# A change to a kernel

A Trainium2 kernel in Tile. Each change is traced through the code before it is run; then its result is given, and at the end why.

## The inputs

From the reference program:

~~~python
D_MODEL = 1024
BATCH = 1
SEQ = 256
DEPTH = 1
CHUNK = 64
Q_BLOCK = 128
EPS = 1e-6
MLSTM_HEADS = 4
MLSTM_HD = D_MODEL // MLSTM_HEADS
MLSTM_W = MLSTM_HEADS * MLSTM_HD
CONV_K = 4
DIFF_HEADS = 8
DIFF_HD = D_MODEL // (2 * DIFF_HEADS)
DIFF_W = DIFF_HEADS * 2 * DIFF_HD
RET_HEADS = 4
RET_HD = D_MODEL // RET_HEADS
RET_W = RET_HEADS * RET_HD
FFN_HIDDEN = -(-8 * D_MODEL // (3 * 256)) * 256
IN_SIZES = (MLSTM_W, MLSTM_W, MLSTM_W, MLSTM_W, MLSTM_HEADS, MLSTM_HEADS,
            DIFF_W, DIFF_W, DIFF_W,
            RET_W, RET_W, RET_W, RET_W,
            3 * D_MODEL)
N_IN = sum(IN_SIZES)
DEPTH_2 = 2
GRID_W = 64
CTX_LEN = 256
N_MIXERS = 2
N_A = (DEPTH_2 + 1) // 2
N_B = DEPTH_2 // 2
D_MIX = D_MODEL
CHUNK_2 = 128
CM_GROUPS = 8
CM_GROUP_DIM = D_MIX // CM_GROUPS
SSM_GROUP = 16
SSM_GROUPS = D_MIX // SSM_GROUP
SSM_STATE = 64
PEER_HEADS = 8
PEER_KEYS = 128
PEER_EXPERTS = PEER_KEYS * PEER_KEYS
PEER_TOPK = 16
PEER_DKEY = 512
PEER_DHALF = PEER_DKEY // 2
def setup_inputs(seed=0):
    out = dict(first_inputs(seed))
    for name, value in second_inputs(seed + 1).items():
        if name != "x":
            out[name + "_2"] = value
    return out
def setup_inputs(seed=0):
    import zlib
    import numpy as np
    out = dict(_drawn_inputs(seed))
    spreads = {}
    factors = {'ctx_2': 64.0,
     'c_ctx_2': 64.0,
     'ada_b_2': 4.336,
     'norm1_g_2': 8.0,
     'norm2_g_2': 8.0,
     'final_g_2': 7.388,
     'cm_ln_g_2': 8.0,
     'cm_ln_b_2': 8.0,
     'cm_b_s_2': 8.0,
     'ssm_lam_re_2': 64.0,
     'ssm_lam_im_2': 44.328,
     'ssm_log_step_2': 56.384,
     'ssm_b_re_2': 64.0,
     'ssm_b_im_2': 64.0,
     'ssm_c_re_2': 64.0,
     'ssm_c_im_2': 64.0,
     'peer_w_q_2': 5.151,
     'peer_keys_2': 5.132,
     'peer_u_2': 5.716,
     'peer_v_2': 5.097}
    for name, (base, spread) in spreads.items():
        noise = np.random.default_rng([zlib.crc32(name.encode()), seed]).standard_normal(out[name].shape)
        drawn = base * np.exp(spread * noise) if base else spread * noise
        out[name] = __import__('jax').numpy.asarray(drawn.astype(out[name].dtype))
    for name, factor in factors.items():
        out[name] = (out[name] * factor).astype(out[name].dtype)
    return out
~~~

## The kernel

This version passes the check below. Parts that the changes do not touch are left out, as marked.

~~~python
import math
from contextlib import ExitStack
import numpy as np
import concourse.bass as bass
import concourse.tile as tile
from concourse import bacc, mybir
from concourse._compat import with_exitstack
from concourse.bass_utils import run_bass_kernel_spmd
F32 = mybir.dt.float32
F32R = mybir.dt.float32r
I32 = mybir.dt.int32
U32 = mybir.dt.uint32
# ... lines 13 to 15 left out
P = 128
S = 256
D = 1024
KD = 8
NT = 2
EPS = 1e-6
BIG = 3.0e38
FH = 22
# ... lines 24 to 29 stand in the diff
    def __init__(self, c, src, n, size=4096):
        self.per = n // 2
        self.tiles = []
        self.n = 2048 // self.per
        for h in range(2):
# ... lines 35 to 37 left out
            t = c.wp.tile([P, 2048], F32, tag="w", name="w")
            c.nc.sync.dma_start(t[:, : hi - lo], src[:, lo:hi])
# ... lines 40 to 50 left out
        self.I = I
# ... lines 52 to 54 left out
        self.lo_pool = 0.0
    def clone(self, **pools):
        c = Ctx(self.tc, self.I, {})
        c.__dict__.update(self.__dict__)
        c.__dict__.update(pools)
        return c
    def low(self):
        return self.tc.high_priority(-LOW)
    def ps(self, pool=None):
        return (pool or self.psum).tile([P, 512], F32, tag="b", name="psb")
    def w(self, src, n, size=4096):
        return Weights(self, src, n, size)
    def half(self):
        return self.tmp.tile([P, 512], F32, tag="half", name="half")
    def setup(self):
        nc, I, pers = self.nc, self.I, self.pers
# ... lines 71 to 74 left out
        self.ident = load("ident", [P, P])
        self.adab = load("ada_b_t", [P, 2, 48])
        self.ng = load("norm_g_t", [P, 2, 2, KD])
        cv = load("cvec", [P, KD, 2])
        self.sc = pers.tile([P, KD, 2], F32, name="sc")
# ... lines 80 to 82 left out
    def evac(self, out, in_, scale=None, bias=None, eng=None):
        nc = self.nc
        if eng is None:
            self.flip ^= 1
            eng = "a" if self.flip else "v"
        if eng == "a":
            if scale is None and bias is None:
                nc.scalar.copy(out, in_)
            elif bias is None:
                nc.scalar.mul(out, in_, scale)
            else:
                nc.scalar.activation(out, in_, AF.Identity, bias=bias, scale=1.0 if scale is None else scale)
        else:
            if scale is None and bias is None:
                nc.vector.tensor_copy(out, in_)
            elif bias is None:
                nc.vector.tensor_scalar(out, in_, scale, None, ALU.mult)
            elif scale is None:
                nc.vector.tensor_scalar(out, in_, bias, None, ALU.add)
            else:
                nc.vector.tensor_scalar(out, in_, scale, bias, ALU.mult, ALU.add)
# ... lines 104 to 119 left out
    def transpose_tok(self, src, dst, scale=None, bias=None, eng=None):
# ... lines 121 to 148 left out
    def norm_feat(self, src, scale, bias, put, perm=False):
        nc = self.nc
        r = self.rstd(self.sumsq([[src[:, t, cc * 512 : (cc + 1) * 512] for cc in range(2)] for t in range(NT)]), D, NT)
        for t in range(NT):
            for cc in range(2):
                xh = self.rows_scaled(src, r, t, cc)
                ps = self.ps()
                for b in range(4):
                    nc.tensor.transpose(ps[:, b * P : (b + 1) * P], xh[:, b * P : (b + 1) * P], self.ident)
                full = self.half().rearrange("p (b s) -> p b s", b=4)
                for b in range(4):
                    k = 4 * cc + b
                    o, i = full[:, b, :], ps[:, b * P : (b + 1) * P]
                    if perm:
                        o = o.rearrange("p (a j) -> p a j", a=4)
                        i = i.rearrange("p (j a) -> p a j", a=4)
                    self.evac(o, i, scale=scale[:, k : k + 1], bias=None if bias is None else bias[:, k : k + 1])
                put(t, cc, full)
    def norm_h3(self, pool, src, scale, bias=None, perm=False):
        hh, hl = (pool.tile([P, KD, S], F32R, tag=f"hs{j}", name=f"hs{j}") for j in range(2))
        def put(t, cc, full):
            o = (slice(None), slice(4 * cc, 4 * cc + 4), slice(t * P, (t + 1) * P))
            self.nc.scalar.copy(hh[o], full)
            self.nc.vector.tensor_tensor(hl[o], full, hh[o].bitcast(F32), ALU.subtract)
        self.norm_feat(src, scale, bias, put, perm)
        return hh, hl
    def transpose_h3(self, pool, src, tags, scale=None):
# ... lines 176 to 194 left out
    def split(self, src, pool=None, tag="sp", n=1024, bufs=SPLB):
# ... lines 196 to 201 left out
        eng = nc.vector
# ... lines 203 to 207 left out
    def mm_tok(self, ps, w, hT, t):
        for k in range(KD):
            self.nc.tensor.matmul(ps, hT[:, k, t * P : (t + 1) * P], w[k], start=k == 0, stop=k == KD - 1)
    def mm3_tok(self, w, h3, pool=None):
        hh, hl = h3
        mm = self.nc.tensor.matmul
        outs = [self.ps(pool) for _ in range(NT)]
# ... lines 215 to 238 left out
def first_block(c, x):
    nc, I = c.nc, c.I
    tc = c.tc
    with ExitStack() as ctx:
        b1 = ctx.enter_context(tc.tile_pool(name="b1", bufs=1))
        g = b1.tile([P, 4, KD], F32, name="gains")
        nc.scalar.dma_start(g, I["norm_gains_t"])
        h3 = c.norm_h3(b1, x, g[:, 0, :])
# ... lines 247 to 285 left out
        with tc.tile_pool(name="ml", bufs=1) as ml:
# ... lines 287 to 320 left out
            gt = ml.tile([P, NT, 2, 4], F32, name="gt")
# ... lines 322 to 344 left out
            den = ml.tile([P, NT, 4], F32, name="den")
# ... lines 346 to 391 left out
        with tc.tile_pool(name="rt", bufs=1) as rt:
# ... lines 393 to 433 left out
        with ExitStack() as dctx:
# ... lines 435 to 441 left out
            with tc.tile_pool(name="lm", bufs=1) as lm:
                lmb = lm.tile([P, 4, 64], F32, name="lmb")
                nc.scalar.dma_start(lmb, I["diff_lambda"].partition_broadcast(P))
                pr = lm.tile([P, 2, 64], F32, name="pr")
# ... lines 446 to 514 left out
        ob = ctx.enter_context(tc.tile_pool(name="ob", bufs=1))
        gb = ob.tile([P, 2, D], F32, name="gb")
        for j in range(2):
            nc.scalar.dma_start(gb[:, j, :], I["norm_gains"][2 * j + 1 : 2 * j + 2, :].partition_broadcast(P))
        def add_norm(acc, j):
            r = c.rstd(c.sumsq(acc), D, NT)
            for t in range(NT):
                for cc in range(2):
                    cs = slice(cc * 512, (cc + 1) * 512)
                    tt = c.half()
                    nc.vector.scalar_tensor_tensor(tt, acc[t][cc], r[:, t : t + 1], gb[:, j, cs], ALU.mult, ALU.mult)
                    nc.vector.tensor_tensor(x[:, t, cs], x[:, t, cs], tt, ALU.add)
        y3 = c.transpose_h3(b1, y, ("hs0", "hs1"))
        acc = [[None, None], [None, None]]
        for cc in range(2):
            outs = c.mm3_tok(c.w(I["w_out_t"][cc], KD), y3)
            for t in range(NT):
                acc[t][cc] = outs[t]
        add_norm(acc, 0)
        h3 = c.norm_h3(b1, x, g[:, 2, :])
        acc = [[c.ps() for _ in range(2)] for _ in range(NT)]
        fh = {}
        SKEW = 1
        with tc.tile_pool(name="ff", bufs=1) as fp:
            for i in range(FH + SKEW):
# ... lines 540 to 546 stand in the diff
                    nc.scalar.activation(sl, ps[:, :S], AF.Silu)
                    nc.vector.tensor_tensor(sl, sl, ps[:, S : 2 * S], ALU.mult)
                    fh[i] = c.split(sl, fp, "fs", S, SKEW + 2)
                f = i - SKEW
# ... lines 551 to 557 left out
def acc_mm(c, acc, a3, b3, first, last):
    for t in range(NT):
        ts_ = slice(t * P, (t + 1) * P)
# ... lines 561 to 566 left out
def modulation(c, layer, pool):
    nc, I = c.nc, c.I
    modT = pool.tile([P, 48, 2], F32, tag="modT", name="modT", bufs=2)
    for ch in range(12):
        wt = c.w(I["ada_w_t"][layer, ch], KD)
        ps = c.ps()
        for k in range(KD):
            nc.tensor.matmul(ps[:2, :], c.sc[:, k, :], wt[k], start=k == 0, stop=k == KD - 1)
        row = c.half()[:2, :]
        c.evac(row, ps[:2, :])
        pt = c.ps()
        for b in range(4):
            nc.tensor.transpose(pt[:, b * 2 : b * 2 + 2], row[:, b * P : (b + 1) * P], c.ident[:2, :2])
        ab = c.adab[:, layer, ch * 4 : ch * 4 + 4].unsqueeze(2).to_broadcast([P, 4, 2])
        nc.vector.tensor_tensor(
            modT[:, ch * 4 : ch * 4 + 4, :], pt[:, :8].rearrange("p (b j) -> p b j", b=4), ab, ALU.add
        )
    return modT
def norm_scale(c, modT, j, which, gain):
    a = c.pers.tile([P, KD], F32, tag="nscale", name="nscale", bufs=4)
    i = 1 if which == 0 else 4
    c.nc.vector.scalar_tensor_tensor(a, modT[:, i * 8 : i * 8 + 8, j], 1.0, gain, ALU.add, ALU.mult)
    i -= 1
    return a, modT[:, i * 8 : i * 8 + 8, j]
def gate_bcast(c, modT, j, which, pool, tag="gate"):
    nc = c.nc
    i = 2 if which == 0 else 5
    g = pool.tile([P, D], F32, tag=tag, name="gate", bufs=1)
    for half in range(2):
        ps = c.ps()
        for b in range(4):
            col = modT[:, i * 8 + half * 4 + b, j : j + 1].to_broadcast([P, P])
            nc.tensor.matmul(ps[:, b * P : (b + 1) * P], col, c.ident, start=True, stop=True)
        c.evac(g[:, half * 512 : (half + 1) * 512], ps)
    return g
def gated_add(c, x, gate, t, cc, val):
    nc = c.nc
    cs = slice(cc * 512, (cc + 1) * 512)
    tt = c.half()
    nc.vector.tensor_tensor(tt, val, gate[:, cs], ALU.mult)
    nc.vector.tensor_tensor(x[:, t, cs], x[:, t, cs], tt, ALU.add)
def chunk_mixer(c, hp, h3, x, gate):
    nc, I = c.nc, c.I
    with c.tc.tile_pool(name="cm", bufs=1) as cm:
# ... lines 611 to 652 left out
        for cc in range(2):
# ... lines 654 to 656 left out
def fuse_keys(c, layer, pool):
    nc, I = c.nc, c.I
    md = c.dram.tile([4, P, 4096], F32, name=f"wqk{layer}")
    for h in range(8):
        wt = c.w(I["wq_t"][layer, h], 2)
        dst = md[h // 2].rearrange("p (k j m) -> p k j m", k=KD, j=4)
        for a in range(2):
            ks = pool.tile([P, 2, P], F32, tag="ks", name="ks", bufs=2)
            nc.sync.dma_start(ks, I["keys_t"][layer, h, :, a])
            st = pool.tile([P, KD, P], F32, tag="mst", name="mst", bufs=1)
            wv = wt[a].rearrange("p (t d) -> p t d", t=2)
            for k4 in range(2):
                ps = c.ps()
                for b in range(4):
                    k = 4 * k4 + b
                    for kt in range(2):
                        nc.tensor.matmul(
                            ps[:, b * P : (b + 1) * P], wv[:, kt, k * P : (k + 1) * P], ks[:, kt, :],
                            start=kt == 0, stop=kt == 1,
                        )
                nc.scalar.copy(st[:, 4 * k4 : 4 * k4 + 4, :], ps.rearrange("p (b m) -> p b m", b=4))
            nc.scalar.dma_start(dst[:, :, 2 * (h % 2) + a, :], st)
    return md
def peer_route(c, md, h3, pool):
    nc, I = c.nc, c.I
    ids = pool.tile([P, NT, P], F32, tag="pids", name="pids")
    gts = pool.tile([P, NT, P], F32, tag="pgts", name="pgts")
    with c.tc.tile_pool(name="rt", bufs=1) as rp:
        v16 = rp.tile([P, 2, NT, 8, 16], F32, name="v16")
        i16 = rp.tile([P, 2, NT, 8, 16], U32, name="i16")
        for hp in range(4):
# ... lines 688 to 700 left out
        for dst, src in ((cand, va), (cid, fi)):
# ... lines 702 to 712 left out
        ti = rp.tile([P, NT * 8, 16], U32, name="ti")
# ... lines 714 to 729 left out
        sm = rp.tile([P, NT * 8], F32, name="gsum")
        nc.vector.tensor_reduce(sm, gv, AX.X, ALU.add)
        nc.vector.reciprocal(sm, sm)
        nc.vector.tensor_tensor(gv, gv, sm.unsqueeze(2).to_broadcast([P, NT * 8, 16]), ALU.mult)
    return ids, gts
# ... lines 735 to 740 left out
    nc.vector.max(v[:, 8:16], s2[:, :n])
    nc.vector.max_index(i[:, 8:16], v[:, 8:16], s2[:, :n])
def peer_sparse(c, h, idx, gts, x, gate, sp):
# ... lines 744 to 750 stand in the diff
        return gt
    for t in range(NT):
        acc = sp.tile([P, D], F32, tag="pacc", name="pacc")
        nc.vector.memset(acc, 0.0)
        for hd in range(8):
            hs = slice(hd * 16, hd * 16 + 16)
            for s in range(hd * 16, hd * 16 + 16):
                gt = gather(I["peer_u_rows"], t, s)
                nc.vector.tensor_tensor_reduce(
                    out=gt, in0=gt, in1=h[:, t, :], scale=1.0, scalar=0.0, op0=ALU.mult, op1=ALU.add,
                    accum_out=act[:, t, s : s + 1],
                )
            nc.scalar.activation(act[:, t, hs], act[:, t, hs], AF.Gelu_apprx_tanh)
            nc.vector.tensor_tensor(act[:, t, hs], act[:, t, hs], gts[:, t, hs], ALU.mult)
            for s in range(hd * 16, hd * 16 + 16):
                gt = gather(I["peer_v_rows"], t, s)
                nc.vector.scalar_tensor_tensor(acc, gt, act[:, t, s : s + 1], acc, ALU.mult, ALU.add)
        g = gate(sp, "gat_g")
        for cc in range(2):
            gated_add(c, x, g, t, cc, acc[:, cc * 512 : (cc + 1) * 512])
GQ = 8
NQ = P // GQ
RES = 2
NB = 16
def peer_dense(c, layer, h3, md, x, gate, hp, between=None, ahead=0):
    nc, I = c.nc, c.I
    tc = c.tc
    with ExitStack() as ctx:
# ... lines 779 to 783 left out
        sl = pg.tile([P, 3, S], F32, name="slots")
        with tc.tile_pool(name="pi", bufs=1) as pi:
            ids, gts = peer_route(c, md, h3, pi)
            with tc.tile_pool(name="pk", bufs=1) as pk:
# ... lines 788 to 800 left out
        with tc.tile_pool(name="pr", bufs=1) as pr:
            for nb in range(NB):
                stg = pr.tile([P, NQ - RES, GQ, 16], F32, tag="gstg", name="gstg", bufs=2)
                for n4 in range(4):
# ... lines 805 to 811 left out
                    for i in range(4):
                        n = n0 + i
                        o1 = pr.tile([P, P], F32, tag="o1", name="o1", bufs=6)
                        eng = nc.gpsimd if n % 8 in POOL1 else nc.vector
                        eng.tensor_scalar(o1, c.iota128, sl[:, 0, n : n + 1], sl[:, 2, n : n + 1], ALU.is_equal, ALU.mult)
                        nc.tensor.matmul(ps[:, i * P : (i + 1) * P], o2[:, i, :], o1, start=True, stop=True)
                    ns = slice(n4 * 4, n4 * 4 + 4)
                    pv = ps.rearrange("p (n q k) -> p q k n", n=4, q=NQ)
                    for q in range(RES):
                        nc.scalar.copy(gq[q][:, nb, :, ns], pv[:, q])
                    nc.scalar.copy(
                        stg.rearrange("p q k n -> p (q k) n")[:, :, ns],
# ... lines 824 to 831 stand in the diff
        wsp = {}
        A = {}
        G = {}
        def up(k):
# ... lines 836 to 842 stand in the diff
            A[k] = w
        def mid(k):
            q = k // GQ
# ... lines 846 to 872 left out
TWO_PI = 2.0 * math.pi
CW1 = 6.28125
CW2 = 0.0019350051879882812
CW3 = TWO_PI - CW1 - CW2
LN2_HI = 0.693145751953125
LN2_LO = math.log(2.0) - LN2_HI
# ... lines 879 to 885 stand in the diff
    md = c.dram.tile([NS, P, NP * 512], F32, name="ssm_m")
# ... lines 887 to 1062 stand in the diff
    uv = uT.rearrange("p t (q j) -> p t q j", q=32)
    for q in range(pairs.start // NP, pairs.stop // NP):
        m = c.w(md[q], 2, NP * 512).tiles[0].rearrange("p (a j m) -> p a j m", a=NP, j=4)
        for p2 in range(NP // 2):
            ps = c.ps()
            for a in range(2):
                for j in range(4):
                    c.nc.tensor.matmul(
                        ps[:, (a * 4 + j) * 64 : (a * 4 + j + 1) * 64], m[:, p2 * 2 + a, j, :],
                        uv[:, :, q * NP + p2 * 2 + a, :], start=True, stop=True,
                    )
            pr = q * NP + p2 * 2 - pairs.start
            c.evac(Sx[:, pr : pr + 2].rearrange("p a d r j -> p (a d r j)"), ps, eng="a")
# ... lines 1076 to 1082 left out
def ssm_scan_x(c, mats, Sx, H):
    nc = c.nc
    A1, A2 = mats[0], mats[1]
    for i in range(63):
        t1 = c.sm.tile([P, 32, 2, 2], F32, tag="st1", name="st1", bufs=2)
        t2 = c.sm.tile([P, 32, 2, 2], F32, tag="st2", name="st2", bufs=2)
# ... lines 1089 to 1092 left out
def ssm_scan_ctx(c, pool, mats, Sx, last, pairs):
    nc = c.nc
    n = pairs.stop - pairs.start
    A1, A2 = mats[0][:, pairs], mats[1][:, pairs]
    cur = None
    for i in range(64):
# ... lines 1099 to 1102 left out
        else:
            t1 = pool.tile([P, n, 2, 2], F32, tag="st1", name="st1", bufs=2)
            t2 = pool.tile([P, n, 2, 2], F32, tag="st2", name="st2", bufs=2)
            nc.vector.tensor_tensor(t1, A1, cur, ALU.mult)
            nc.vector.tensor_tensor(t2, A2, _view(cur, 1, [[4, n], [2, 2], [-1, 2]]), ALU.mult)
            nc.vector.tensor_tensor(t1, t1, s, ALU.add)
            nc.vector.tensor_tensor(out, t1, t2, ALU.add)
        cur = out
    nc.vector.tensor_copy(last[:, pairs], cur)
def ssm_ctx(c, mats, modT, ctx, last, pool):
    nc, I = c.nc, c.I
    a, b = norm_scale(c, modT, 1, 0, c.ng[:, 1, 0, :])
    hT = pool.tile([P, KD, S], F32, tag="big", name="chT")
    c.norm_feat(
        ctx, a, b, lambda t, cc, f: c.evac(hT[:, 4 * cc : 4 * cc + 4, t * P : (t + 1) * P], f, eng="a"), perm=True
    )
# ... lines 1119 to 1131 stand in the diff
        Sx = pool.tile([P, 16, 2, 2, 64], F32, tag="big", name="cSx")
        ssm_inject(c, mats, uT, Sx, pairs)
        ssm_scan_ctx(c, pool, mats, Sx, last, pairs)
def ssm_mixer(c, mats, modT, x, gate, last):
    nc, I = c.nc, c.I
    with c.tc.tile_pool(name="sx", bufs=1) as sx:
# ... lines 1138 to 1140 left out
        with c.tc.tile_pool(name="sn", bufs=1) as sn:
            a, b = norm_scale(c, modT, 0, 0, c.ng[:, 1, 0, :])
            h3 = c.norm_h3(sn, x, a, b, perm=True)
            for cc in range(2):
                outs = c.mm3_tok(c.w(I["ssm_w_in_t"][cc], KD), h3)
# ... lines 1146 to 1149 left out
        with c.tc.tile_pool(name="sy", bufs=1) as sy:
# ... lines 1151 to 1177 left out
        with c.tc.tile_pool(name="so", bufs=1) as so:
# ... lines 1179 to 1198 left out
            for cc in range(2):
# ... lines 1200 to 1205 left out
                pv = c.mm3_tok(c.w(I["ssm_w_out_t"][cc], KD), y3)
                for t in range(NT):
                    nc.vector.tensor_tensor(sgs[t], sgs[t], pv[t], ALU.mult)
                    gated_add(c, x, gate, t, cc, sgs[t])
@with_exitstack
def tile_block(ctx: ExitStack, tc: tile.TileContext, I, out):
    nc = tc.nc
    pool = lambda name, bufs, **k: ctx.enter_context(tc.tile_pool(name=name, bufs=bufs, **k))
    pers = pool("pers", 1)
    PS = bass.MemoryType.PSUM
    c = Ctx(
# ... lines 1217 to 1223 stand in the diff
    c.setup()
    x = pers.tile([P, NT, D], F32, name="x")
    nc.scalar.dma_start(x, I["x"].rearrange("(t p) d -> p t d", p=P))
# ... lines 1227 to 1289 stand in the diff
        a, b = norm_scale(c, mod1, 0, 1, c.ng[:, 1, 1, :])
        peer_dense(c, 1, c.norm_h3(p, x, a, b), md1, x, lambda pl: gate_bcast(c, mod1, 0, 1, pl), p, None, 32)
    with tc.tile_pool(name="fin", bufs=1) as p:
        fg = c.bcast_row(p, I["final_g"], D, "fg")
# ... lines 1294 to 1299 left out
def kernel(**inputs):
# ... lines 1301 to 1303 left out
    I = {
        k: nc.dram_tensor(k, v.shape, mybir.dt.from_np(v.dtype), kind="ExternalInput").ap() for k, v in arrays.items()
    }
# ... lines 1307 to 1310 left out
    return np.asarray(r.results[0]["out"]).reshape(1, S, D)
def _kt(w, n=512):
    K, N = w.shape
    a = w.reshape(K // P, P, N // n, n).transpose(2, 1, 0, 3)
    return np.ascontiguousarray(a.reshape(N // n, P, (K // P) * n))
def _fk(w):
# ... lines 1317 to 1322 stand in the diff
    return np.ascontiguousarray(np.moveaxis(a, -1, 0))
def constants():
    f = np.float32
    c = {}
    c["ident"] = np.eye(P, dtype=f)
# ... lines 1328 to 1330 left out
    lg = np.log(1.0 - 2.0 ** (-5.0 - np.arange(4, dtype=np.float64)))
    rel = np.arange(S)[None, :] - np.arange(P)[:, None]
    dec = np.where(rel[:, None, :] >= 0, np.exp(lg[None, :, None] * np.maximum(rel, 0)[:, None, :]), 0.0) / 16.0
# ... lines 1334 to 1352 left out
        return np.concatenate([np.sin(ang), np.cos(ang)], axis=-1)
# ... lines 1354 to 1356 left out
def second_layout(i):
# ... lines 1358 to 1372 left out
    k = j["peer_keys"].reshape(2, 8, 2, P, 2, P)
    o["keys_t"] = np.ascontiguousarray(k.transpose(0, 1, 5, 2, 4, 3))
    o["peer_u_rows"] = np.ascontiguousarray(j["peer_u"][0])
    o["peer_v_rows"] = np.ascontiguousarray(j["peer_v"][0])
    u = j["peer_u"].reshape(2, 32, 4, P, KD, P)
    o["peer_u_t"] = np.ascontiguousarray(u.transpose(0, 1, 5, 2, 4, 3).reshape(2, 32, P, 4096))
    v = j["peer_v"].reshape(2, 32, 4, P, D)
    o["peer_v_t"] = np.ascontiguousarray(v.transpose(0, 1, 3, 2, 4).reshape(2, 32, P, 4096))
    def gp(a):
        a = a.reshape((2, 32, 2, 64) + a.shape[3:])
        a = np.moveaxis(a, (2, 3), (0, 1))
        return a.reshape((P,) + a.shape[2:])
    ls = np.broadcast_to(j["ssm_log_step"][0][:, :, None], (2, 64, 64))
# ... lines 1386 to 1395 stand in the diff
    return o
def first_layout(i):
    o = {}
    o["x"] = np.ascontiguousarray(i["x"][0])
    g = i["norm_gains"][0]
    o["norm_gains"] = np.ascontiguousarray(g)
# ... lines 1402 to 1406 left out
    o["w_gate"] = np.ascontiguousarray(w[:, 4096:4104].reshape(KD, P, 8).transpose(1, 0, 2))
    o["conv_t"] = np.ascontiguousarray(i["mlstm_conv"][0].reshape(4, 16, P).transpose(2, 1, 0))
# ... lines 1409 to 1419 left out
~~~

## The check

Each version is built for the chip and then run in the instruction-level simulator with its race detector on. The run must end, and the outputs must be finite and agree with the reference within bounds. A version can fail by a data race, a semaphore race, a deadlock, NaN or inf, wrong values, a read of memory that it has not written, or a refusal by the build. The simulator fills memory that was never written with NaN and refuses most reads of bytes that still belong to an earlier tile. Tile gives a tile its slot at its first write; tiles of one tag take their slots in the order in which the code first writes them, while other ready work may be reordered; a deadlock over slots is found when the kernel is built.

## Change 1, to the kernel above

~~~diff
--- before.py
+++ after.py
@@ -24,6 +24,7 @@
 LOW = 10**7
 SPLB = 3
 POOL1 = (1, 5)
+GAT = 2
 CAND = [16, 8, 5, 4, 3, 2, 2, 2] + [1] * 8
 NCAND = sum(CAND)
 class Weights:
@@ -540,7 +541,7 @@
                 if i < FH:
                     if i % 2 == 0:
                         wi = c.w(I["w_ffn_in_f"][i // 2], 4)
-                    ps = c.ps()
+                    ps = c.ps(c.psum2)
                     for a in range(2):
                         c.mm3_feat(ps[:, a * S : (a + 1) * S], wi[2 * (i % 2) + a], h3)
                     sl = fp.tile([P, S], F32, tag="fg", name="fg", bufs=2)
@@ -744,7 +745,7 @@
     nc, I = c.nc, c.I
     act = sp.tile([P, NT, P], F32, name="act")
     def gather(tab, t, s):
-        gt = sp.tile([P, D], F32, tag="gat", name="gat", bufs=3)
+        gt = sp.tile([P, D], F32, tag="gat", name="gat", bufs=GAT)
         nc.gpsimd.indirect_dma_start(
             out=gt, out_offset=None, in_=tab, in_offset=bass.IndirectOffsetOnAxis(ap=idx[:, t, s : s + 1], axis=0)
         )
@@ -824,8 +825,8 @@
                         ps.rearrange("p (n k) -> p k n", n=4)[:, RES * GQ :, :],
                     )
                 nc.sync.dma_start(spill[:, :, nb, :].rearrange("q p f -> p q f"), stg.rearrange("p q k n -> p q (k n)"))
-            if between is not None:
-                between()
+        if between is not None:
+            between()
         acc = [[c.ps() for _ in range(2)] for _ in range(NT)]
         NBLK = P
         SKEW = 2
@@ -836,7 +837,7 @@
             nonlocal ub
             if k % 4 == 0:
                 ub = c.w(I["peer_u_t"][layer, k // 4], 4)
-            ps = c.ps()[:, :S]
+            ps = c.ps(c.psum2)[:, :S]
             c.mm3_feat(ps, ub[k % 4], h3)
             w = pd.tile([P, S], F32, tag="pw", name="pw", bufs=2 + ahead)
             nc.scalar.activation(w, ps, AF.Gelu_apprx_tanh)
@@ -879,7 +880,7 @@
 MAGIC = 12582912.0
 NP = 4
 NS = 32 // NP
-def ssm_build(c, pool, side=None):
+def ssm_build(c, pool, sb):
     nc, I, tc = c.nc, c.I, c.tc
     A1 = pool.tile([P, 32, 2, 2], F32, name="A1")
     A2 = pool.tile([P, 32, 2, 2], F32, name="A2")
@@ -887,176 +888,173 @@
     gd = c.dram.tile([NS, P, NP * 512], F32, name="ssm_g")
     td = c.dram.tile([P, 4096], F32, name="ssm_t")
     eng = nc.gpsimd
-    with tc.tile_pool(name="sb", bufs=1, side=side) as sb:
-        W = 64
-        par = sb.tile([P, 3, W], F32, name="par")
-        nc.scalar.dma_start(par, I["ssm_par"])
-        lr, li = par[:, 0], par[:, 1]
-        b = sb.tile([P, 2, W, 16], F32, name="sbb")
-        cc_ = sb.tile([P, 2, W, 16], F32, name="scc")
-        nc.scalar.dma_start(b, I["ssm_b_t"])
-        nc.scalar.dma_start(cc_, I["ssm_c_t"])
-        def small(name):
-            return sb.tile([P, W], F32, name=name)
-        def tt(o, a, bb, op):
-            eng.tensor_tensor(o, a, bb, op)
-        step, mag, phi, k, r, t1, t2 = (small(f"s{i}") for i in range(7))
-        xi = sb.tile([P, W], I32, name="xi")
-        def exp(o, x, n, q):
-            nc.vector.tensor_scalar(x, x, 88.0, -87.0, ALU.min, ALU.max)
-            nc.vector.tensor_scalar(n, x, 1.0 / math.log(2.0), MAGIC, ALU.mult, ALU.add)
-            nc.vector.tensor_scalar(n, n, -MAGIC, None, ALU.add)
-            nc.vector.scalar_tensor_tensor(q, n, -LN2_HI, x, ALU.mult, ALU.add)
-            nc.vector.scalar_tensor_tensor(q, n, -LN2_LO, q, ALU.mult, ALU.add)
-            nc.vector.tensor_scalar(o, q, 1.0 / 5040.0, None, ALU.mult)
-            for f in (720.0, 120.0, 24.0, 6.0, 2.0, 1.0):
-                nc.vector.scalar_tensor_tensor(o, o, 1.0 / f, q, ALU.add, ALU.mult)
-            nc.vector.tensor_scalar(o, o, 1.0, None, ALU.add)
-            nc.vector.tensor_scalar(n, n, 127.0, None, ALU.add)
-            nc.vector.tensor_copy(xi, n)
-            nc.vector.tensor_scalar(xi, xi, 23, None, ALU.logical_shift_left)
-            nc.vector.tensor_tensor(o, o, xi.bitcast(F32), ALU.mult)
-        exp(step, par[:, 2], t1, t2)
-        tt(mag, lr, step, ALU.mult)
-        nc.vector.tensor_copy(phi, mag)
-        exp(mag, phi, t1, t2)
-        tt(phi, li, step, ALU.mult)
-        nc.vector.tensor_scalar(k, phi, 1.0 / TWO_PI, MAGIC, ALU.mult, ALU.add)
-        nc.vector.tensor_scalar(k, k, -MAGIC, None, ALU.add)
-        nc.vector.scalar_tensor_tensor(r, k, -CW1, phi, ALU.mult, ALU.add)
-        nc.vector.scalar_tensor_tensor(r, k, -CW2, r, ALU.mult, ALU.add)
-        nc.vector.scalar_tensor_tensor(r, k, -CW3, r, ALU.mult, ALU.add)
-        nc.vector.tensor_scalar(r, r, 3.1415925, -3.1415925, ALU.min, ALU.max)
-        sn, hs = small("sn"), small("hs")
-        nc.scalar.activation(sn, r, AF.Sin)
-        nc.scalar.activation(hs, r, AF.Sin, scale=0.5)
-        tt(hs, hs, hs, ALU.mult)
-        nc.vector.tensor_scalar(hs, hs, -2.0, 1.0, ALU.mult, ALU.add)
-        pw = sb.tile([P, 5, 2, W], F32, name="pw")
-        tt(pw[:, 1, 0], mag, hs, ALU.mult)
-        tt(pw[:, 1, 1], mag, sn, ALU.mult)
-        ar, ai = pw[:, 1, 0], pw[:, 1, 1]
-        den, am1 = small("den"), small("am1")
-        cr, ci = small("cr"), small("ci")
-        tt(t1, lr, lr, ALU.mult)
-        tt(t2, li, li, ALU.mult)
-        tt(den, t1, t2, ALU.add)
-        nc.vector.reciprocal(den, den)
-        nc.vector.tensor_scalar(am1, ar, -1.0, None, ALU.add)
-        tt(t1, am1, lr, ALU.mult)
-        tt(t2, ai, li, ALU.mult)
-        tt(cr, t1, t2, ALU.add)
-        tt(cr, cr, den, ALU.mult)
-        tt(t1, ai, lr, ALU.mult)
-        tt(t2, am1, li, ALU.mult)
-        tt(ci, t1, t2, ALU.subtract)
-        tt(ci, ci, den, ALU.mult)
-        def cmul(ore, oim, xr, xi, yr, yi, w1, w2):
-            tt(w1, xr, yr, ALU.mult)
-            tt(w2, xi, yi, ALU.mult)
-            tt(ore, w1, w2, ALU.subtract)
-            tt(w1, xr, yi, ALU.mult)
-            tt(w2, xi, yr, ALU.mult)
-            tt(oim, w1, w2, ALU.add)
-        for n in (2, 3, 4):
-            cmul(pw[:, n, 0], pw[:, n, 1], pw[:, n - 1, 0], pw[:, n - 1, 1], ar, ai, t1, t2)
-        for j in range(2):
-            src = pw[:, 4, j].rearrange("p (d q) -> p q d", d=2)
-            if j == 0:
-                nc.vector.tensor_copy(A1[:, :, :, 0], src)
-                nc.vector.tensor_copy(A1[:, :, :, 1], src)
+    W = 64
+    par = sb.tile([P, 3, W], F32, name="par")
+    nc.scalar.dma_start(par, I["ssm_par"])
+    lr, li = par[:, 0], par[:, 1]
+    def small(name):
+        return sb.tile([P, W], F32, name=name)
+    def tt(o, a, bb, op):
+        eng.tensor_tensor(o, a, bb, op)
+    step, mag, phi, k, r, t1, t2 = (small(f"s{i}") for i in range(7))
+    xi = sb.tile([P, W], I32, name="xi")
+    def exp(o, x, n, q):
+        nc.vector.tensor_scalar(x, x, 88.0, -87.0, ALU.min, ALU.max)
+        nc.vector.tensor_scalar(n, x, 1.0 / math.log(2.0), MAGIC, ALU.mult, ALU.add)
+        nc.vector.tensor_scalar(n, n, -MAGIC, None, ALU.add)
+        nc.vector.scalar_tensor_tensor(q, n, -LN2_HI, x, ALU.mult, ALU.add)
+        nc.vector.scalar_tensor_tensor(q, n, -LN2_LO, q, ALU.mult, ALU.add)
+        nc.vector.tensor_scalar(o, q, 1.0 / 5040.0, None, ALU.mult)
+        for f in (720.0, 120.0, 24.0, 6.0, 2.0, 1.0):
+            nc.vector.scalar_tensor_tensor(o, o, 1.0 / f, q, ALU.add, ALU.mult)
+        nc.vector.tensor_scalar(o, o, 1.0, None, ALU.add)
+        nc.vector.tensor_scalar(n, n, 127.0, None, ALU.add)
+        nc.vector.tensor_copy(xi, n)
+        nc.vector.tensor_scalar(xi, xi, 23, None, ALU.logical_shift_left)
+        nc.vector.tensor_tensor(o, o, xi.bitcast(F32), ALU.mult)
+    exp(step, par[:, 2], t1, t2)
+    tt(mag, lr, step, ALU.mult)
+    nc.vector.tensor_copy(phi, mag)
+    exp(mag, phi, t1, t2)
+    tt(phi, li, step, ALU.mult)
+    nc.vector.tensor_scalar(k, phi, 1.0 / TWO_PI, MAGIC, ALU.mult, ALU.add)
+    nc.vector.tensor_scalar(k, k, -MAGIC, None, ALU.add)
+    nc.vector.scalar_tensor_tensor(r, k, -CW1, phi, ALU.mult, ALU.add)
+    nc.vector.scalar_tensor_tensor(r, k, -CW2, r, ALU.mult, ALU.add)
+    nc.vector.scalar_tensor_tensor(r, k, -CW3, r, ALU.mult, ALU.add)
+    nc.vector.tensor_scalar(r, r, 3.1415925, -3.1415925, ALU.min, ALU.max)
+    sn, hs = small("sn"), small("hs")
+    nc.scalar.activation(sn, r, AF.Sin)
+    nc.scalar.activation(hs, r, AF.Sin, scale=0.5)
+    tt(hs, hs, hs, ALU.mult)
+    nc.vector.tensor_scalar(hs, hs, -2.0, 1.0, ALU.mult, ALU.add)
+    pw = sb.tile([P, 5, 2, W], F32, name="pw")
+    tt(pw[:, 1, 0], mag, hs, ALU.mult)
+    tt(pw[:, 1, 1], mag, sn, ALU.mult)
+    ar, ai = pw[:, 1, 0], pw[:, 1, 1]
+    den, am1 = small("den"), small("am1")
+    cr, ci = small("cr"), small("ci")
+    tt(t1, lr, lr, ALU.mult)
+    tt(t2, li, li, ALU.mult)
+    tt(den, t1, t2, ALU.add)
+    nc.vector.reciprocal(den, den)
+    nc.vector.tensor_scalar(am1, ar, -1.0, None, ALU.add)
+    tt(t1, am1, lr, ALU.mult)
+    tt(t2, ai, li, ALU.mult)
+    tt(cr, t1, t2, ALU.add)
+    tt(cr, cr, den, ALU.mult)
+    tt(t1, ai, lr, ALU.mult)
+    tt(t2, am1, li, ALU.mult)
+    tt(ci, t1, t2, ALU.subtract)
+    tt(ci, ci, den, ALU.mult)
+    def cmul(ore, oim, xr, xi, yr, yi, w1, w2):
+        tt(w1, xr, yr, ALU.mult)
+        tt(w2, xi, yi, ALU.mult)
+        tt(ore, w1, w2, ALU.subtract)
+        tt(w1, xr, yi, ALU.mult)
+        tt(w2, xi, yr, ALU.mult)
+        tt(oim, w1, w2, ALU.add)
+    for n in (2, 3, 4):
+        cmul(pw[:, n, 0], pw[:, n, 1], pw[:, n - 1, 0], pw[:, n - 1, 1], ar, ai, t1, t2)
+    for j in range(2):
+        src = pw[:, 4, j].rearrange("p (d q) -> p q d", d=2)
+        if j == 0:
+            nc.vector.tensor_copy(A1[:, :, :, 0], src)
+            nc.vector.tensor_copy(A1[:, :, :, 1], src)
+        else:
+            nc.vector.tensor_scalar(A2[:, :, :, 0], src, -1.0, None, ALU.mult)
+            nc.vector.tensor_copy(A2[:, :, :, 1], src)
+    mt = sb.tile([P, NP, 2, 2, 4, 2, 16], F32, name="mt")
+    gb = sb.tile([P, NP, 2, 2, 5, 2, 16], F32, name="gb")
+    eng.memset(mt, 0.0)
+    eng.memset(gb, 0.0)
+    shp = [P, 2, NP, 16]
+    for q in range(NS):
+        b = sb.tile([P, 2, 2, NP, 16], F32, tag="sbb", name="sbb", bufs=2)
+        cc_ = sb.tile([P, 2, 2, NP, 16], F32, tag="scc", name="scc", bufs=2)
+        nc.scalar.dma_start(b, I["ssm_b_t"][q])
+        nc.scalar.dma_start(cc_, I["ssm_c_t"][q])
+        def bc(v):
+            v = v.rearrange("p (d q) -> p d q", d=2)[:, :, q * NP : (q + 1) * NP]
+            return v.unsqueeze(3).to_broadcast(shp)
+        w1 = sb.tile(shp, F32, tag="w1", name="w1", bufs=2)
+        w2 = sb.tile(shp, F32, tag="w2", name="w2", bufs=2)
+        cur = None
+        for n in range(4):
+            nx = sb.tile([P, 2, 2, NP, 16], F32, tag="pb", name="pb", bufs=2)
+            if n == 0:
+                cmul(nx[:, 0], nx[:, 1], bc(cr), bc(ci), b[:, 0], b[:, 1], w1, w2)
             else:
-                nc.vector.tensor_scalar(A2[:, :, :, 0], src, -1.0, None, ALU.mult)
-                nc.vector.tensor_copy(A2[:, :, :, 1], src)
-        mt = sb.tile([P, NP, 2, 2, 4, 2, 16], F32, name="mt")
-        gb = sb.tile([P, NP, 2, 2, 5, 2, 16], F32, name="gb")
-        eng.memset(mt, 0.0)
-        eng.memset(gb, 0.0)
-        shp = [P, 2, NP, 16]
-        for q in range(NS):
-            def cut(v):
-                return v.rearrange("p (d q) c -> p d q c", d=2)[:, :, q * NP : (q + 1) * NP, :]
-            def bc(v):
-                v = v.rearrange("p (d q) -> p d q", d=2)[:, :, q * NP : (q + 1) * NP]
-                return v.unsqueeze(3).to_broadcast(shp)
-            w1 = sb.tile(shp, F32, tag="w1", name="w1", bufs=2)
-            w2 = sb.tile(shp, F32, tag="w2", name="w2", bufs=2)
-            cur = None
-            for n in range(4):
-                nx = sb.tile([P, 2, 2, NP, 16], F32, tag="pb", name="pb", bufs=2)
-                if n == 0:
-                    cmul(nx[:, 0], nx[:, 1], bc(cr), bc(ci), cut(b[:, 0]), cut(b[:, 1]), w1, w2)
-                else:
-                    cmul(nx[:, 0], nx[:, 1], cur[:, 0], cur[:, 1], bc(ar), bc(ai), w1, w2)
-                cur = nx
-                for d in range(2):
-                    ti = 3 - n if d == 0 else n
-                    for g2 in range(2):
-                        hp = slice(g2 * 64, g2 * 64 + 64)
-                        for ri in range(2):
-                            c.evac(mt[hp, :, d, ri, ti, g2, :], cur[hp, ri, d], eng="a")
-            cur = None
-            for n in range(5):
-                nx = sb.tile([P, 2, 2, NP, 16], F32, tag="pb", name="pb", bufs=2)
-                if n == 0:
-                    nc.vector.tensor_copy(nx[:, 0], cut(cc_[:, 0]))
-                    nc.vector.tensor_copy(nx[:, 1], cut(cc_[:, 1]))
-                else:
-                    cmul(nx[:, 0], nx[:, 1], cur[:, 0], cur[:, 1], bc(ar), bc(ai), w1, w2)
-                cur = nx
-                for d in range(2):
-                    bi = n if d == 0 else 4 - n
-                    for g2 in range(2):
-                        hp = slice(g2 * 64, g2 * 64 + 64)
-                        nc.scalar.copy(gb[hp, :, d, 0, bi, g2, :], cur[hp, 0, d])
-                        nc.scalar.mul(gb[hp, :, d, 1, bi, g2, :], cur[hp, 1, d], -1.0)
-            ms = sb.tile([P, NP, 4, P], F32, tag="ms", name="ms", bufs=2)
-            ts_ = sb.tile([P, NP, 4, 32], F32, tag="ts", name="ts")
-            eng.memset(ts_, 0.0)
-            for pr in range(NP):
-                ps = c.ps()
-                for d in range(2):
+                cmul(nx[:, 0], nx[:, 1], cur[:, 0], cur[:, 1], bc(ar), bc(ai), w1, w2)
+            cur = nx
+            for d in range(2):
+                ti = 3 - n if d == 0 else n
+                for g2 in range(2):
+                    hp = slice(g2 * 64, g2 * 64 + 64)
                     for ri in range(2):
-                        j = d * 2 + ri
-                        nc.tensor.transpose(
-                            ps[:, j * P : (j + 1) * P], mt[:, pr, d, ri].rearrange("p a g c -> p (a g c)"), c.ident
-                        )
-                c.evac(ms[:, pr], ps.rearrange("p (j m) -> p j m", j=4))
-            nc.scalar.dma_start(md[q], ms.rearrange("p a j m -> p (a j m)"))
+                        c.evac(mt[hp, :, d, ri, ti, g2, :], cur[hp, ri, d], eng="a")
+        cur = None
+        for n in range(5):
+            nx = sb.tile([P, 2, 2, NP, 16], F32, tag="pb", name="pb", bufs=2)
+            if n == 0:
+                nc.vector.tensor_copy(nx[:, 0], cc_[:, 0])
+                nc.vector.tensor_copy(nx[:, 1], cc_[:, 1])
+            else:
+                cmul(nx[:, 0], nx[:, 1], cur[:, 0], cur[:, 1], bc(ar), bc(ai), w1, w2)
+            cur = nx
             for d in range(2):
-                b0 = 1 if d == 0 else 0
-                for ri in range(2):
-                    nc.scalar.dma_start(
-                        gd[q].rearrange("p (a d r m) -> p a d r m", a=NP, d=2, r=2)[:, :, d, ri],
-                        gb[:, :, d, ri, b0 : b0 + 4].rearrange("p a t g c -> p a (t g c)"),
-                    )
-            rep = sb.tile([P, NP, 2, 2, 4, 32], F32, tag="ms", name="rep", bufs=2)
+                bi = n if d == 0 else 4 - n
+                for g2 in range(2):
+                    hp = slice(g2 * 64, g2 * 64 + 64)
+                    nc.scalar.copy(gb[hp, :, d, 0, bi, g2, :], cur[hp, 0, d])
+                    nc.scalar.mul(gb[hp, :, d, 1, bi, g2, :], cur[hp, 1, d], -1.0)
+        ms = sb.tile([P, NP, 4, P], F32, tag="ms", name="ms", bufs=2)
+        ts_ = sb.tile([P, NP, 4, 32], F32, tag="ts", name="ts")
+        eng.memset(ts_, 0.0)
+        for pr in range(NP):
+            ps = c.ps()
             for d in range(2):
                 for ri in range(2):
-                    src = mt[:, :, d, ri, 3 if d == 0 else 0].rearrange("p a g c -> p a (g c)")
-                    c.evac(rep[:, :, d, ri], src.unsqueeze(2).to_broadcast([P, NP, 4, 32]))
-            for pr2 in range(NP // 2):
-                ps = c.ps()
-                for j in range(2):
-                    pr = pr2 * 2 + j
-                    for d in range(2):
-                        b0 = 0 if d == 0 else 1
-                        for ri in range(2):
-                            nc.tensor.matmul(
-                                ps[:, (d * 2 + j) * P : (d * 2 + j + 1) * P],
-                                rep[:, pr, d, ri].rearrange("p t m -> p (t m)"),
-                                gb[:, pr, d, ri, b0 : b0 + 4].rearrange("p t g c -> p (t g c)"),
-                                start=ri == 0, stop=ri == 1,
-                            )
-                pv = ps.rearrange("p (d j t m) -> p d j t m", d=2, j=2, t=4)
-                for r4 in range(4):
-                    rp = slice(r4 * 32, r4 * 32 + 32)
-                    o = ts_[rp, pr2 * 2 : pr2 * 2 + 2]
-                    nc.vector.tensor_copy(o[:, :, r4:4, :], pv[rp, 0, :, 0 : 4 - r4, :])
-                    nc.vector.tensor_tensor(
-                        o[:, :, 0 : r4 + 1, :], o[:, :, 0 : r4 + 1, :], pv[rp, 1, :, 3 - r4 : 4, :], ALU.add
+                    j = d * 2 + ri
+                    nc.tensor.transpose(
+                        ps[:, j * P : (j + 1) * P], mt[:, pr, d, ri].rearrange("p a g c -> p (a g c)"), c.ident
                     )
-            nc.scalar.dma_start(td[:, q * NP * P : (q + 1) * NP * P], ts_.rearrange("p a t m -> p (a t m)"))
+            c.evac(ms[:, pr], ps.rearrange("p (j m) -> p j m", j=4))
+        nc.scalar.dma_start(md[q], ms.rearrange("p a j m -> p (a j m)"))
+        for d in range(2):
+            b0 = 1 if d == 0 else 0
+            for ri in range(2):
+                nc.scalar.dma_start(
+                    gd[q].rearrange("p (a d r m) -> p a d r m", a=NP, d=2, r=2)[:, :, d, ri],
+                    gb[:, :, d, ri, b0 : b0 + 4].rearrange("p a t g c -> p a (t g c)"),
+                )
+        rep = sb.tile([P, NP, 2, 2, 4, 32], F32, tag="ms", name="rep", bufs=2)
+        for d in range(2):
+            for ri in range(2):
+                src = mt[:, :, d, ri, 3 if d == 0 else 0].rearrange("p a g c -> p a (g c)")
+                c.evac(rep[:, :, d, ri], src.unsqueeze(2).to_broadcast([P, NP, 4, 32]))
+        for pr2 in range(NP // 2):
+            ps = c.ps()
+            for j in range(2):
+                pr = pr2 * 2 + j
+                for d in range(2):
+                    b0 = 0 if d == 0 else 1
+                    for ri in range(2):
+                        nc.tensor.matmul(
+                            ps[:, (d * 2 + j) * P : (d * 2 + j + 1) * P],
+                            rep[:, pr, d, ri].rearrange("p t m -> p (t m)"),
+                            gb[:, pr, d, ri, b0 : b0 + 4].rearrange("p t g c -> p (t g c)"),
+                            start=ri == 0, stop=ri == 1,
+                        )
+            pv = ps.rearrange("p (d j t m) -> p d j t m", d=2, j=2, t=4)
+            for r4 in range(4):
+                rp = slice(r4 * 32, r4 * 32 + 32)
+                o = ts_[rp, pr2 * 2 : pr2 * 2 + 2]
+                nc.vector.tensor_copy(o[:, :, r4:4, :], pv[rp, 0, :, 0 : 4 - r4, :])
+                nc.vector.tensor_tensor(
+                    o[:, :, 0 : r4 + 1, :], o[:, :, 0 : r4 + 1, :], pv[rp, 1, :, 3 - r4 : 4, :], ALU.add
+                )
+        nc.scalar.dma_start(td[:, q * NP * P : (q + 1) * NP * P], ts_.rearrange("p a t m -> p (a t m)"))
     return A1, A2, md, gd, td
 def ssm_inject(c, mats, uT, Sx, pairs):
     md = mats[2]
@@ -1119,13 +1117,11 @@
     uT = pool.tile([P, NT, D], F32, name="cuT")
     for cc in range(2):
         wt = c.w(I["ssm_w_in_t"][cc], KD)
-        outs = [c.ps() for _ in range(NT)]
-        for k in range(KD):
-            for t in range(NT):
-                nc.tensor.matmul(outs[t], hT[:, k, t * P : (t + 1) * P], wt[k], start=k == 0, stop=k == KD - 1)
         for t in range(NT):
+            ps = c.ps()
+            c.mm_tok(ps, wt, hT, t)
             u = c.half()
-            c.evac(u, outs[t], eng="a")
+            c.evac(u, ps, eng="a")
             nc.vector.transpose(uT[:, t, cc * 512 : (cc + 1) * 512], u)
     for hf in range(2):
         pairs = slice(hf * 16, hf * 16 + 16)
@@ -1217,7 +1213,7 @@
         tc, I,
         dict(
             pers=pers, wp=pool("wp", 5), sm=pool("sm", 4), tmp=pool("tmp", 4), spl=pool("spl", 1),
-            psum=pool("ps", 6, space=PS), psum2=pool("ps2", 2, space=PS),
+            psum=pool("ps", 5, space=PS), psum2=pool("ps2", 2, space=PS),
             dram=pool("dram", 1, space=bass.MemoryType.DRAM),
         ),
     )
@@ -1227,63 +1223,63 @@
     xc = pers.tile([P, NT, D], F32, name="xc")
     nc.scalar.dma_start(xc, I["ctx"].rearrange("(t p) d -> p t d", p=P))
     last = pers.tile([P, 32, 2, 2], F32, name="last")
-    bg = c.clone(psum=c.psum2, tmp=pool("tmp2", 1))
+    bg = c.clone(psum=pool("ps3", 1, space=PS), tmp=pool("tmp2", 1))
     mod0 = modulation(c, 0, pers)
+    with tc.tile_pool(name="sb", bufs=1, side="right") as sb:
+        with c.low():
+            mats = ssm_build(bg.clone(psum=c.psum2), pers, sb)
+        with tc.tile_pool(name="c0", bufs=1) as p:
+            a, b = norm_scale(c, mod0, 1, 0, c.ng[:, 0, 0, :])
+            chunk_mixer(c, p, c.norm_h3(p, xc, a, b), xc, gate_bcast(c, mod0, 1, 0, p))
+        with tc.tile_pool(name="fk", bufs=1) as p:
+            md0 = fuse_keys(c, 0, p)
+    rside = ExitStack()
+    sp = rside.enter_context(tc.tile_pool(name="sp", bufs=1, side="right"))
+    idx = sp.tile([P, NT, P], I32, name="idx")
+    gts = sp.tile([P, NT, P], F32, name="gts")
+    h = sp.tile([P, NT, D], F32, name="htok")
+    with tc.tile_pool(name="c1", bufs=1) as p:
+        a, b = norm_scale(c, mod0, 1, 1, c.ng[:, 0, 1, :])
+        h3 = [p.tile([P, KD, S], F32R, name=f"hs{j}") for j in range(2)]
+        def put(t, cc, full):
+            o = (slice(None), slice(4 * cc, 4 * cc + 4), slice(t * P, (t + 1) * P))
+            nc.scalar.copy(h3[0][o], full)
+            nc.vector.tensor_tensor(h3[1][o], full, h3[0][o].bitcast(F32), ALU.subtract)
+            ps = c.ps()
+            for k in range(4):
+                nc.tensor.transpose(ps[:, k * P : (k + 1) * P], full[:, k, :], c.ident)
+            c.evac(h[:, t, cc * 512 : (cc + 1) * 512], ps)
+        c.norm_feat(xc, a, b, put)
+        ids, g0 = peer_route(c, md0, h3, p)
+        nc.vector.tensor_copy(idx, ids)
+        nc.vector.tensor_copy(gts, g0)
+        mod1 = modulation(c, 1, pers)
+        md1 = fuse_keys(c, 1, p)
     with c.low():
-        mats = ssm_build(bg, pers, side="right")
-    with tc.tile_pool(name="c0", bufs=1) as p:
-        a, b = norm_scale(c, mod0, 1, 0, c.ng[:, 0, 0, :])
-        chunk_mixer(c, p, c.norm_h3(p, xc, a, b), xc, gate_bcast(c, mod0, 1, 0, p))
-    with tc.tile_pool(name="fk", bufs=1) as p:
-        md0 = fuse_keys(c, 0, p)
-    with tc.tile_pool(name="sp", bufs=1, side="right") as sp:
-        idx = sp.tile([P, NT, P], I32, name="idx")
-        gts = sp.tile([P, NT, P], F32, name="gts")
-        h = sp.tile([P, NT, D], F32, name="htok")
-        with tc.tile_pool(name="c1", bufs=1) as p:
-            a, b = norm_scale(c, mod0, 1, 1, c.ng[:, 0, 1, :])
-            h3 = [p.tile([P, KD, S], F32R, name=f"hs{j}") for j in range(2)]
-            def put(t, cc, full):
-                o = (slice(None), slice(4 * cc, 4 * cc + 4), slice(t * P, (t + 1) * P))
-                nc.scalar.copy(h3[0][o], full)
-                nc.vector.tensor_tensor(h3[1][o], full, h3[0][o].bitcast(F32), ALU.subtract)
-                ps = c.ps()
-                for k in range(4):
-                    nc.tensor.transpose(ps[:, k * P : (k + 1) * P], full[:, k, :], c.ident)
-                c.evac(h[:, t, cc * 512 : (cc + 1) * 512], ps)
-            c.norm_feat(xc, a, b, put)
-            ids, g0 = peer_route(c, md0, h3, p)
-            nc.vector.tensor_copy(idx, ids)
-            nc.vector.tensor_copy(gts, g0)
+        peer_sparse(bg, h, idx, gts, xc, lambda pl, tag: gate_bcast(bg, mod0, 1, 1, pl, tag), sp)
+    c.lo_pool = 0.6
+    first_block(c, x)
+    c.lo_pool = 0.25
+    for t in range(NT):
+        for cc in range(2):
+            cs = slice(cc * 512, (cc + 1) * 512)
+            pos = c.half()
+            nc.scalar.dma_start(pos, I["pos"][t * P : (t + 1) * P, cs])
+            nc.vector.tensor_tensor(x[:, t, cs], x[:, t, cs], pos, ALU.add)
+    with tc.tile_pool(name="x0", bufs=1) as p:
+        a, b = norm_scale(c, mod0, 0, 0, c.ng[:, 0, 0, :])
+        chunk_mixer(c, p, c.norm_h3(p, x, a, b), x, gate_bcast(c, mod0, 0, 0, p))
+    c.lo_pool = 0.0
+    def ssm_c():
+        rside.close()
+        sc = rside.enter_context(tc.tile_pool(name="sc", bufs=1, side="right"))
         with c.low():
-            peer_sparse(bg, h, idx, gts, xc, lambda pl, tag: gate_bcast(bg, mod0, 1, 1, pl, tag), sp)
-        c.lo_pool = 0.6
-        first_block(c, x)
-        c.lo_pool = 0.25
-        for t in range(NT):
-            for cc in range(2):
-                cs = slice(cc * 512, (cc + 1) * 512)
-                pos = c.half()
-                nc.scalar.dma_start(pos, I["pos"][t * P : (t + 1) * P, cs])
-                nc.vector.tensor_tensor(x[:, t, cs], x[:, t, cs], pos, ALU.add)
-        with tc.tile_pool(name="x0", bufs=1) as p:
-            a, b = norm_scale(c, mod0, 0, 0, c.ng[:, 0, 0, :])
-            chunk_mixer(c, p, c.norm_h3(p, x, a, b), x, gate_bcast(c, mod0, 0, 0, p))
-        later = {}
-        def between():
-            later["mod1"] = modulation(c, 1, pers)
-            with tc.tile_pool(name="fk", bufs=1) as p:
-                later["md1"] = fuse_keys(c, 1, p)
-        c.lo_pool = 0.0
-    with tc.tile_pool(name="sc", bufs=1, side="right") as sc:
-        def ssm_c():
-            between()
-            with c.low():
-                ssm_ctx(bg.clone(wp=sc, tmp=sc), mats, later["mod1"], xc, last, sc)
-        with tc.tile_pool(name="x1", bufs=1) as p:
-            a, b = norm_scale(c, mod0, 0, 1, c.ng[:, 0, 1, :])
-            peer_dense(c, 0, c.norm_h3(p, x, a, b), md0, x, lambda pl: gate_bcast(c, mod0, 0, 1, pl), p, ssm_c)
-    mod1, md1 = later["mod1"], later["md1"]
+            wsc = rside.enter_context(tc.tile_pool(name="wsc", bufs=2, side="right"))
+            ssm_ctx(bg.clone(wp=wsc, tmp=sc), mats, mod1, xc, last, sc)
+    with tc.tile_pool(name="x1", bufs=1) as p:
+        a, b = norm_scale(c, mod0, 0, 1, c.ng[:, 0, 1, :])
+        peer_dense(c, 0, c.norm_h3(p, x, a, b), md0, x, lambda pl: gate_bcast(c, mod0, 0, 1, pl), p, ssm_c, 15)
+    rside.close()
     with tc.tile_pool(name="x2", bufs=1) as p:
         ssm_mixer(c, mats, mod1, x, gate_bcast(c, mod1, 0, 0, p), last)
     with tc.tile_pool(name="x3", bufs=1) as p:
@@ -1317,6 +1313,8 @@
     K, N = w.shape
     a = w.reshape(KD, P, N // 512, 4, P).transpose(2, 1, 3, 0, 4)
     return np.ascontiguousarray(a.reshape(N // 512, P, 4096))
+def _by_pairs(v):
+    return np.ascontiguousarray(v.reshape(P, 2, 2, NS, NP, 16).transpose(3, 0, 1, 2, 4, 5))
 def _vec(v):
     a = np.asarray(v)
     a = a.reshape(a.shape[:-1] + (-1, P))
@@ -1386,10 +1384,10 @@
     par = np.stack([gp(j["ssm_lam_re"][0]), gp(j["ssm_lam_im"][0]), gp(ls)], axis=1)
     o["ssm_par"] = np.ascontiguousarray(par.reshape(P, 3, 64))
     b = np.stack([gp(j["ssm_b_re"][0]), gp(j["ssm_b_im"][0])], axis=1)
-    o["ssm_b_t"] = np.ascontiguousarray(b.reshape(P, 2, 64, 16))
+    o["ssm_b_t"] = _by_pairs(b)
     cr, ci = (np.swapaxes(j[n][0], -1, -2) for n in ("ssm_c_re", "ssm_c_im"))
     cc = np.stack([gp(cr), gp(ci)], axis=1)
-    o["ssm_c_t"] = np.ascontiguousarray(cc.reshape(P, 2, 64, 16))
+    o["ssm_c_t"] = _by_pairs(cc)
     o["ssm_d"] = np.ascontiguousarray(j["ssm_d"])
     o["ssm_w_in_t"] = _kt(j["ssm_w_in"][0])
     o["ssm_w_out_t"] = _kt(j["ssm_w_out"][0])
~~~

### Trace

1. The diff, in order.
 - `GAT = 2`: the `gat` tag in `sp` drops from 3 to 2 slots.
 - `first_block` FFN and `up(k)`: `ps` now comes from `psum2`.
 - `between()` leaves the `pr` pool block.
 - `ssm_build` takes pool `sb`; `b` and `cc_` become per-q tiles, tags `sbb` and `scc`, bufs 2.
 - `ssm_ctx`: two PSUM outputs become one at a time through `mm_tok`.
 - `psum` goes from 6 to 5; new pool `ps3` has 1.
 - `tile_block`: `sb` wraps c0 and fk; `mod1` and `md1` move into c1; `rside` holds `sp`, then `sc` and `wsc`; `ahead` becomes 15.
 - Host: `_by_pairs` lays out `ssm_b_t` and `ssm_c_t`.

2. PSUM total. Each tile is `[P, 512]` F32, 2048 bytes, one bank. 5 + 2 + 1 = 8 banks per partition, which is what the Trainium skill's PSUM page gives. The geometry fits exactly.

3. Does any printed region need more than 5 live `psum` banks? `y3` products: cc=0 fills 2, cc=1 fills 2, all held until `add_norm`: 4. FFN: `acc` holds 4 and the `ps` of each i is now in `psum2`: 4. `peer_dense`: `acc` holds 4, `up` uses `psum2`, and `gate_bcast` takes one at a time: 4 + 1 = 5. `modulation`: `ps`, then `pt`, at most 2. `ssm_mixer`: `pv` holds 2, with `sgs` formed in left-out lines. The attention bodies are left out, so their count cannot be formed. No printed region reaches 6.

4. `psum2` has 2 slots. The printed users are `ssm_build` through `bg.clone(psum=c.psum2)`, then the FFN, then `up`. In `ssm_build`, each `ps` gets four transposes or eight matmuls, is evacuated and dies. In the FFN both halves a=0,1 fill columns 0:256 and 256:512, then Silu and the multiply read them. `up` is read by one Gelu. One live tile per step in these users, and first writes follow code order, so the low-priority build tiles take their turns before the later ones and wait on nothing later.

5. `ps3` has one slot. Old `ssm_ctx` held `outs` for t=0,1 together, which would stall on one bank. New code: `ps`, 8 matmuls k=0..7 with `start=k == 0`, evac to `u`, transpose to `uT`, then t=1. One live bank. `norm_feat`, `ssm_inject` and both halves of `gate_bcast` also evacuate before asking again. The single slot suffices.

6. Does `mm_tok` need more weight slots? t=0 reads `wt[0..7]` over both 2048-column tiles, and t=1 returns to `wt[0]`, so both tiles live together. A one-slot `w` would deadlock here; the clone passes `wp=wsc` with `bufs=2`. For cc=1, the first new tile waits for t=1's k=3 read of cc=0, which is earlier code. `ssm_inject` asks for size NP*512 = 2048 and uses `.tiles[0]`: one slot. That closes on `bufs=2`.

7. Host layout. `gp` gives (128, 2, 32, 16); the stack gives (128, ri, d, 32, 16). `_by_pairs` reshapes 32 into (NS=8, NP=4) and transposes to (8, 128, ri, d, 4, 16). Tile `b` is `[P, 2, 2, NP, 16]`, so `b[:, 0]` is `[P, 2, 4, 16]`, equal to `shp`. q=0 holds pairs 0..3, q=3 pairs 12..15, q=7 pairs 28..31, as the old `cut` with `q * NP`. `bc` still slices `cr` and `ar` by the same q. Both `b` and `cc_` come in by DMA before `cmul` or the copies, and tag slots turn over every two q. The values agree.

8. `mt` and `gb` are zeroed once; each q rewrites the same g2 diagonal blocks, so no stale block remains. `ts_` is zeroed inside each q. `A1` and `A2` stay in `pers`, outliving `sb`; `md`, `gd`, `td` are DRAM tiles.

9. Right-side stack. `sb` closes, `sp` opens and its first write waits for build accesses. Inside `ssm_c`, `rside.close()` frees `sp`, all of whose readers (`peer_sparse`) are already traced. `sc` and `wsc` then enter the same reusable ExitStack; the final `rside.close()` comes after `x1`. `sc` tiles wait for earlier work only. Is there a cycle with foreground `sm` tags shared by `bg`? Tags are taken in code order, and each of these `sm` tiles has its last reader in code before its slot is needed again, so the waiting foreground depends only on earlier instructions. No cycle.

10. Names and lifetimes. `mod1` and `md1` are assigned before `ssm_c`, x2 and x3 use them. `modT` has bufs 2, for mod0 and mod1. `nscale` has 4 slots, each dead after its norm. `idx` and `gts` are copied before the gathers. The gather has `gt` written, then read; with 2 slots the third waits for the first's reader.

11. Space. `sb` in bytes: par 768, thirteen smalls 3328, xi 256, pw 2560, mt 8192, gb 10240, sbb 2048, scc 2048, w1 and w2 2048, pb 2048, ms 16384, ts 2048: 51968. It now lives with c0, whose printed part is hs0 and hs1 16384 plus gate 4096. Pool `cm` is left out, so that total cannot be formed. During dense layer 0, pw is 17 x 1024 = 17408; the right side holds big 16384, cuT 8192, w 16384 and smaller tiles, while `pr` is already closed and `sp` released. Layer 1 takes 34 x 1024 for pw without the right side. `pd`'s remaining tiles are left out, so this total cannot be formed either.

12. Does the move of `between()` break the data flow? Spill writes to DRAM and `gq` copies are all traced before it, and `acc` is first written after it. `ssm_ctx` only touches `xc`, `last` and its own pools. The order stays tracked.

13. Weighing. No step gives a certain fault. The riskiest new access is the second pass of `mm_tok` over both `w` tiles under one PSUM slot, closed by `wsc` with `bufs=2` and by the evac inside the t loop. What remains is a refusal for space at c0 with `sb` or at dense layer 0, or a left-out body that holds six banks. The forecast is a pass.

Verdict before the run: it passes the check (chance of passing: 77 in 100).

### Result

The version passed the check.

## Why change 1 passed

A near version deadlocked:

~~~text
DeadlockException: Deadlock detected!
Tile w_16202 (needed by I-16203, InstDMACopy from kernel.py::40) is waiting for a slot of tag 'w' (without tag= or offset=, a tile's tag is its name) of pool 'sc' (bufs=1); all of that tag's slots are held by w_16200.
Tile psb_24605 (needed by I-24606, InstMatmult from kernel.py::1068) is waiting for a slot of tag 'b' of pool 'ps' (bufs=5); all of that tag's slots are held by psb_24551, psb_24561, psb_24573, psb_24583, psb_24595.
[cut]
~~~

From that version to this one:

~~~diff
--- before.py
+++ after.py
@@ -1275,5 +1275,6 @@
         sc = rside.enter_context(tc.tile_pool(name="sc", bufs=1, side="right"))
         with c.low():
-            ssm_ctx(bg.clone(wp=sc, tmp=sc), mats, mod1, xc, last, sc)
+            wsc = rside.enter_context(tc.tile_pool(name="wsc", bufs=2, side="right"))
+            ssm_ctx(bg.clone(wp=wsc, tmp=sc), mats, mod1, xc, last, sc)
     with tc.tile_pool(name="x1", bufs=1) as p:
         a, b = norm_scale(c, mod0, 0, 1, c.ng[:, 0, 1, :])
~~~

The weak point is the `ssm_w_in_t` loop in `ssm_ctx`. `ps3` has one bank, so the product runs t outer through `mm_tok`: k=0..7 for t=0, then k=0..7 for t=1. `c.w(..., KD)` makes two 2048-column tiles, with `self.per = n // 2` = 4. Matmuls t=0, k=4..7 need the second tile, while t=1, k=0..3 still have to read the first, and they come later in code and need the single bank.

With `wp=sc` (bufs=1) the second tile waits for the first one's release, the first waits for t=1, and t=1 waits for t=0. That is a cycle. The message names it: `w_16202` waits for tag 'w' of pool 'sc', held by `w_16200`. The only differing lines give `wp=wsc` with `bufs=2`, so both tiles are live together.

The removed loop (k outer, t inner) finished tile one before tile two, so one slot sufficed there, at the price of two live banks. The second wait, `psb_24605` on pool 'ps', is likely downstream of the stuck low-priority work; the message is cut and names no link. The rule, a slot is freed only after all its readers, fits the message, which names only the holder.

On a chip. No chip run of this version is shown, and a pass in the simulator leaves that open.

The trace in hindsight. The forecast was right. Step 6 decided it: two `w` tiles under one `ps3` bank need `bufs=2`, and it named the one-slot deadlock that the near version shows. Step 12 is false in "`ssm_ctx` only touches `xc`, `last` and its own pools": `norm_scale` takes an `nscale` tile from `c.pers` (bufs=4), and `mats` and `mod1` are read. The byte counts hold on recount: `sb` is 51968, `pw` is 17 x 1024 = 17408, and `w` in `wsc` is 16384. Step 3 rested on left-out attention bodies, step 4's list of `psum2` users on left-out calls, and step 11 on the left-out `cm` and `pd` tiles. The pass settles for the build that five `ps` banks and the space suffice.

To carry over. When a matmul loop is turned from k outer to output tile outer to save a PSUM bank, recount the weight slots: every weight tile is read again by the next output tile, so all of them must be live at once in the pool actually passed as `wp`.
